# A change to a kernel

A Trainium2 kernel in raw Bass. Each change is traced through the code before it is run; then its result is given, and at the end why.

## The inputs

From the reference program:

~~~python
D_MODEL = 1024
BATCH = 1
SEQ = 256
DEPTH = 2
DEC_BATCH = 8
DEC_SEQ = 8
PAST_LEN = 2048
PAGE_SIZE = 128
N_MEM = 256
D_A = 512
K_A = 31
D_B = 1024
K_B = 4
H_B = 8
BW_B = D_B // H_B
LRU_C = 8.0
D_C = 512
H_C = 4
DH_C = D_C // H_C
N_BRANCH = 3
D_IN = 2 * D_A + 2 * D_B + D_C + N_BRANCH * D_MODEL
SPLITS = (2 * D_A, 2 * D_A + D_B, 2 * D_A + 2 * D_B, 2 * D_A + 2 * D_B + D_C)
D_FF = 2816
N_EXPERTS = 8
TOP_K = 2
D_FF_E = 2816
N_DENSE = (DEPTH + 1) // 2
N_MOE = DEPTH // 2
ALPHA = (2.0 * DEPTH) ** 0.25
BETA = (8.0 * DEPTH) ** -0.25
LN_EPS = 1e-5
kernel_name = 'hybrid_conv_rglru_memxattn_decoder_step'
~~~

The reference program's inputs, by name, type and shape:

~~~text
x_prompt: float32 [1, 256, 1024]
x_sample: float32 [8, 8, 1024]
state_conv_a: float32 [2, 8, 30, 512]
state_conv_b: float32 [2, 8, 3, 1024]
state_rglru: float32 [2, 8, 1024]
cache_mem_k: float32 [2, 8, 256, 4, 128]
cache_mem_v: float32 [2, 8, 256, 4, 128]
mem_prompt: float32 [1, 256, 1024]
w_in: float32 [2, 1024, 6656]
b_in: float32 [2, 6656]
w_conv_a: float32 [2, 31, 512]
b_conv_a: float32 [2, 512]
ln_a_g: float32 [2, 512]
ln_a_b: float32 [2, 512]
w_a_out: float32 [2, 512, 1024]
w_conv_b: float32 [2, 4, 1024]
b_conv_b: float32 [2, 1024]
w_rg_a: float32 [2, 8, 128, 128]
b_rg_a: float32 [2, 1024]
w_rg_x: float32 [2, 8, 128, 128]
b_rg_x: float32 [2, 1024]
lru_lambda: float32 [2, 1024]
w_b_out: float32 [2, 1024, 1024]
w_mem_kv: float32 [2, 1024, 1024]
w_c_out: float32 [2, 512, 1024]
w_mix_out: float32 [2, 1024, 1024]
ln1_g: float32 [2, 1024]
ln1_b: float32 [2, 1024]
w_ff_gate: float32 [1, 1024, 2816]
w_ff_up: float32 [1, 1024, 2816]
w_ff_down: float32 [1, 2816, 1024]
w_router: float32 [1, 1024, 8]
b_router: float32 [1, 8]
w_e_gate: float32 [1, 8, 1024, 2816]
w_e_up: float32 [1, 8, 1024, 2816]
w_e_down: float32 [1, 8, 2816, 1024]
ln2_g: float32 [2, 1024]
ln2_b: float32 [2, 1024]
~~~

## The kernel

This version passes the check below. Parts that the changes do not touch are left out, as marked.

~~~python
from contextlib import ExitStack
import concourse.bass as bass
from concourse import mybir
F32 = mybir.dt.float32
F32R = mybir.dt.float32r
I32 = mybir.dt.int32
U32 = mybir.dt.uint32
ALU = mybir.AluOpType
ACT = mybir.ActivationFunctionType
AX = mybir.AxisListType
P = 128
DEPTH = 2
D = 1024
KT = D // P
SEQ, DEC, DSEQ = 256, 8, 8
NSAMP = DEC * DSEQ
T = SEQ + NSAMP
TOK = [0, 128, T - 128]
DUP = 64
N_MEM = 256
D_A, K_A = 512, 31
D_B, K_B = 1024, 4
D_C, H_C = 512, 4
JA, JB, JC = D_A // P, D_B // P, D_C // P
D_IN = 2 * D_A + 2 * D_B + D_C + 3 * D
D_FF = 2816
FT = D_FF // P
NE = 8
CAP = T // 2
CAP_B = CAP - P
NO_ROW = 4096
ALPHA = (2.0 * DEPTH) ** 0.25
EPS = 1e-5
QSCALE = float(P) ** -0.5
LN_STEPS = len(TOK)
HIST = 1 + JB + 2 + JA
SLOTS = 6
E_SLOTS = 11
SPLITS = 3
AHEAD = 2
UNIT = 1024
SBUF_FIRST, SBUF_END = 16512, 229344
# ... lines 43 to 50 stand in the diff
SCORES = [0, 1, 2, 3, 8, 4, 5, 6, 7, 9]
BRANCHES = [(2, "yc"), (0, "ya"), (1, "yb")]
SEG_A = K_A - 1 + DSEQ
SEG_B = K_B - 1 + DSEQ
LEN_A = K_A - 1 + SEQ + DEC * SEG_A
LEN_B = K_B - 1 + SEQ + DEC * SEG_B
_c = 0
COL = {}
for _name, _n in (("b_in", D_IN // P), ("w_conv_a", JA * K_A), ("b_conv_a", JA), ("ln_a_g", JA), ("ln_a_b", JA),
                  ("w_conv_b", JB * K_B), ("b_conv_b", JB), ("b_rg_a", JB), ("b_rg_x", JB), ("ln1_g", JB),
                  ("ln1_b", JB), ("ln2_g", JB), ("ln2_b", JB), ("lam", JB)):
    COL[_name] = _c
    _c += _n
NCOL = _c
PAIR = 2 * UNIT
CHUNKS = [[2 * j, 2 * j + 1] for j in range(5)] + [[FT // 2 - 1]]
NJ = len(CHUNKS)
POSITIONS = []
for _j, _pairs in enumerate(CHUNKS):
    POSITIONS += [("gate", _f) for _f in _pairs] + [("up", _f) for _f in _pairs]
    POSITIONS += [("down", _f) for _f in (CHUNKS[_j - 1] if _j else [])]
POSITIONS += [("down", _f) for _f in CHUNKS[-1]]
NPOS = len(POSITIONS)
HI_A, ALL_B, LO_A = slice(0, P), slice(P, CAP), slice(CAP + CAP_B, 2 * CAP)
GROUPS = P // CAP_B
D_OF = D // GROUPS
AT = {_key: _n for _n, _key in enumerate(POSITIONS)}
MID = 3 * len(CHUNKS[0])
SLOT_OF = [1, 2, 3, 4] + (NJ - 2) * [0, 1, 2, 3, 4, 5] + [1, 2, 3, 0, 5]
RING_ROW = {_s: _n for _n, _s in enumerate(dict.fromkeys(SLOT_OF))}
E_RING = 6
SPLIT_AHEAD, LOAD_AHEAD, LATER = 5, 10, 2
BANK_G, BANK_U, BANK_T, BANK_X, BANK_D, BANK_DB = 0, 1, 2, 3, 4, 6
# ... lines 84 to 98 left out
assert sorted(LAST_LOADS + FIRST_LOADS) == list(range(NPOS)) and len(TURN_LOADS) == NPOS
assert sorted(m - NPOS for m in TURN_LOADS if m >= NPOS) == FIRST_LOADS
assert len(SLOT_OF) == NPOS
assert all(m - before_in_slot(m) >= SPLIT_AHEAD for m in range(NPOS))
ZA_U, ZA_G, ZB, ZG, ZQ, ZM = 0, JA, 2 * JA, 2 * JA + JB, 2 * JA + 2 * JB, 2 * JA + 2 * JB + JC
class Tile:
    def __init__(self, bank, use):
        self.bank, self.use, self.done = bank, use, None
class Plan:
# ... lines 108 to 122 left out
    def step(self, closes=(), unit=None, split=False):
        self.steps += 1
        for key in closes:
            if key not in self.tiles:
                self.tile(*key)
            self.tiles[key].done = self.steps
        if unit is not None:
            self.unit_of[unit] = len(self.unit_done)
            if split:
                self.split[len(self.unit_done)] = len(self.split)
            self.unit_done.append(self.steps)
# ... lines 134 to 147 left out
def make_plan():
    p = Plan()
    for l in range(DEPTH):
# ... lines 151 to 176 left out
        first = p.unit_of[l, "zb", 0]
        for b in range(DEC):
            p.stands_at[p.unit_of[l, "zb", b]] = first + 2 * b
            p.stands_at[p.unit_of[l, "ck", b]] = first + 2 * b + 1
        p.next_bank = turns_of[2]
        for n in range(JB):
            p.step([(l, "zg", n)], (l, "zg", n), split=True)
        for n in range(H_C + 1):
            p.step([(l, "pt", n)])
        for h in range(H_C):
            p.tile(l, "o", h)
        others = [(p.next_bank + n) % BANKS for n in range(4)]
        for n, key in enumerate(ATTEND):
            p.tile(l, *key, bank=others[n % 4])
        p.step([(l, "o", h) for h in range(H_C)])
        for key in ATTEND:
            if key[0] == "ob":
                for n in range(4):
                    p.step([(l, *key)] if n == 3 else [], (l, "cv", 4 * key[1] + n))
            elif key[0] == "g":
                p.step([(l, *key)], (l, *key), split=True)
            else:
                p.step([(l, *key)])
        first = p.unit_of[l, "cv", 0]
        for n in range(KT):
            p.stands_at[p.unit_of[l, "cv", n]] = first + 2 * n
            p.stands_at[p.unit_of[l, "g", 2, n]] = first + 2 * n + 1
        for br, y in BRANCHES:
            for n in range(KT if br != 2 else 0):
                p.step([(l, "g", br, n)], (l, "g", br, n), split=True)
            for n in range(KT):
                if y == "yb":
                    p.step([(l, y, n)], (l, y, n), split=True)
# ... lines 210 to 215 stand in the diff
        p.rows(l, "mix", KT)
        for k in range(KT):
            p.step([(l, "xt", k)])
        if l % 2 == 0:
            for f in range(0, FT, 2):
                for w in "gu":
                    for n in (f, f + 1):
                        p.step([(l, w, n)], (l, w, n), split=True)
            p.rows(l, "down", FT)
            for k in range(KT):
                p.step([(l, "xt2", k)])
    p.step([("router",)])
    p.step([("logits",)])
    p.step([("pos",)])
    p.loop_unit = len(p.unit_done)
    return p
def trunk(nc, x0, x0T, chan, rows, hist, stream, router_w, router_b, experts,
          y, o_a, o_b, o_h, o_k, o_v):
    plan = make_plan()
    n_units = plan.loop_unit
    assert stream.shape[0] == n_units
    with ExitStack() as ctx:
        sbuf_at = [SBUF_FIRST]
        def place(name, shape, at, dt=F32):
            return nc.alloc_sbuf_tensor_at(name, shape, dt, offset=at)
        def sb(name, shape, dt=F32):
            n = 4
            for d in shape[1:]:
                n *= d
            at = sbuf_at[0]
            sbuf_at[0] += (n + 31) // 32 * 32
            assert sbuf_at[0] <= SBUF_END, name
            return place(name, shape, at, dt)
# ... lines 249 to 264 left out
        ones = sb("ones", [P, P])
# ... lines 266 to 290 left out
        def cut(n, a=None):
            at = off[0]
            off[0] += n
            assert off[0] <= ARENA
            v = arena[:, at:at + n]
            return v.rearrange("p (a b) -> p a b", a=a) if a else v
        def cut_r(name, n, a):
            v = place(name, [P, a, n // a], arena_at + 4 * off[0], F32R)
            off[0] += n
            assert off[0] <= ARENA
# ... lines 301 to 309 left out
        sg = blocks_of(v, JA, T)
        v, sah = share(JA * T, ("sah", JA, T))
        ca = blocks_of(v, JA, T)
# ... lines 313 to 319 left out
        gz = blocks_of(v, KT, T)
        v = cut(KT * T)
        pp, mg = blocks_of(v, 10, N_MEM), blocks_of(v, KT, T)
# ... lines 323 to 336 left out
        hist_a = gg_flat[:, 0:JA * DEC * (K_A - 1)].rearrange("p (a b c) -> p a b c", a=JA, b=DEC)
        tail_a = sa_flat[:, 0:JA * 9 * (K_A - 1)].rearrange("p (a b c) -> p a b c", a=JA, b=9)
# ... lines 339 to 433 left out
        conv_a_tap = sem("conv_a_tap")
        negmax = sem("negmax")
        probs = sem("probs")
        dev_ready = sem("dev_ready")
# ... lines 438 to 448 left out
        def tile_of(*key):
            return plan.tiles[key]
        def bank(*key):
            return psum[:, plan.tiles[key].bank, :]
        mem_units = [plan.unit_of[l, "mem", n] for l in range(DEPTH) for n in range(2)]
        def filled(eng, *key):
            eng.wait_ge(mm_done, plan.tiles[key].done)
        def emptied(eng, *key):
            t = plan.tiles[key]
            eng.wait_ge(evac[t.bank], t.use + 1)
        def frees(ins, *key):
            ins.then_inc(evac[plan.tiles[key].bank], 1)
        def take(eng, *key):
            t = plan.tiles[key]
            if t.use:
                eng.wait_ge(evac[t.bank], t.use)
# ... lines 465 to 488 left out
        def near(u, step):
            return (plan.split[u] < sum(done <= step for done in split_steps) + AHEAD and
                    u < sum(done <= step for done in plan.unit_done) + SLOTS)
# ... lines 492 to 497 left out
        def seg_a(j, k, n):
            return ua[:, j, K_A - 1 + SEQ:LEN_A].rearrange("p (b s) -> p b s", b=DEC)[:, :, k:k + n]
# ... lines 500 to 532 left out
        def layer_norm_std(act, n, l=None, name=None, ahead=None):
            act.wait_ge(eps_ready, 1)
            act.activation(turn_top[0:1], ones[0:1, 0:1], ACT.Sqrt)
            if name:
                for c in range(2):
                    filled(act, l, name, 4 + c)
# ... lines 539 to 620 left out
        def _(pool):
            pool.dma_start(par[:], chan.rearrange("l p c -> p l c")).then_inc(par_in, 16)
            pool.memset(ones[:], 1.0).then_inc(const_step, 1)
# ... lines 624 to 632 left out
            pool.affine_select(out=upper[:], in_=ones[:], compare_op=ALU.is_gt, fill=0.0, base=0,
                               pattern=[[1, P]], channel_multiplier=-1).then_inc(const_ready, 1)
            for l in range(DEPTH):
                if l:
                    pool.wait_ge(xn_ready, LN_STEPS * 2 * l)
                pool.dma_start(small[:], hist[l, :, JA * DEC * (K_A - 1):]).then_inc(hist_small_in, 16)
                pool.dma_start(gg_flat[:, 0:JA * DEC * (K_A - 1)], hist[l, :, 0:JA * DEC * (K_A - 1)])\
# ... lines 640 to 644 left out
                pool.memset(ua[:, :, 0:K_A - 1], 0.0).then_inc(hist_ready, 1)
                pool.memset(qpad[:], 0.0).then_inc(hist_ready, 1)
                pool.wait_ge(hist_in, 16 * (l + 1))
                for j in range(JA):
                    pool.tensor_copy(seg_a(j, 0, K_A - 1), hist_a[:, j]).then_inc(hist_ready, 1)
# ... lines 650 to 655 left out
                for n in range(H_C):
                    emptied(pool, l, "k", n)
                for n in range(2):
                    emptied(pool, l, "v", n)
# ... lines 660 to 666 left out
                for j in range(JA):
                    pool.tensor_copy(tail_a[:, j, 0, :], ua[:, j, SEQ:SEQ + K_A - 1]).then_inc(tails_ready, 1)
                    pool.tensor_copy(tail_a[:, j, 1:9, :], seg_a(j, DSEQ, K_A - 1)).then_inc(tails_ready, 1)
                pool.wait_ge(tails_ready, 2 * (JA + JB) * l + 2 * JA)
                pool.dma_start(o_a[l], sa_flat[:, 0:JA * 9 * (K_A - 1)]).then_inc(tail_a_out, 16)
                for j in range(JB):
                    emptied(pool, l, "zb", j)
# ... lines 674 to 730 left out
        def _(act):
# ... lines 732 to 734 left out
            def split_for(step):
                while queue and near(queue[0], step):
                    make_hi(act, queue.pop(0))
            for _ in range(10):
                act.sem_inc(act_placed, 1)
            make_hi(act, queue.pop(0))
            for k in range(KT):
                act.wait_ge(xt_in[k // 4], 16)
                act.copy(xTh[:, k], cb[:, k]).then_inc(xth_ready, 1)
                if k == 3:
                    make_hi(act, queue.pop(0))
            make_hi(act, queue.pop(0))
            split_for(tile_of(0, "za", 0).done)
# ... lines 748 to 752 left out
            def one_ahead():
                if queue:
                    make_hi(act, queue.pop(0))
            def turned_hi(l, name, ln, first):
                for k in range(KT):
                    if k % 2 == 0:
                        filled(act, l, name, k)
                        if k >= 3:
                            act.wait_ge(xtl_ready, first + k - 2)
                        frees(act.activation(xaff[:, k % 3], bank(l, name, k)[:, 0:T], ACT.Identity,
                                             scale=col(l, ln + "_g", k), bias=col(l, ln + "_b", k)), l, name, k)
                    emptied(act, l, name, k)
                    act.copy(xTh[:, k], xaff[:, k % 3]).then_inc(xth_ready, 1)
                    if k == 3:
                        split_for(tile_of(l, name, 0).done)
            def made(*key):
                split_for(tile_of(*key).done)
                filled(act, *key)
# ... lines 771 to 773 left out
            for l in range(DEPTH):
                for n in range(JA):
# ... lines 776 to 781 left out
                    frees(act.activation(sg[:, n], bank(l, "za", 2 * n + 1)[:, 0:T], ACT.Sigmoid,
                                         bias=col(l, "b_in", ZA_G + n)), l, "za", 2 * n + 1)
                split_for(tile_of(l, "q", 0).done)
                act.wait_ge(hist_ready, HIST * l + 1 + JB + 2)
                for n in range(JC):
# ... lines 787 to 789 left out
                    frees(ident_bias(qT[:, n], bank(l, "q", n)[:, 0:T], b), l, "q", n)
                for n in range(H_C):
                    made(l, "k", n)
                    frees(act.copy(kT[:, n], bank(l, "k", n)[:, 0:N_MEM]), l, "k", n)
                for n in range(2):
                    made(l, "v", n)
                    frees(act.copy(vm[:, n], bank(l, "v", n)), l, "v", n)
                def exponentials(n):
                    key = (l, "ps", n) if n < 8 else (l, "ss", n - 8)
                    split_for(tile_of(*key).done)
                    act.wait_ge(negmax, 10 * l + SCORES.index(n) + 1)
                    frees(act.activation(pp[:, n], bank(*key)[:, 0:N_MEM], ACT.Exp, bias=stat[:, 20 + n:21 + n],
                                         scale=QSCALE, accum_out=stat[:, 30 + n:31 + n]), *key)
                for n in range(JB):
                    for m in {5: (0, 1), 6: (2, 3), 7: (8, )}.get(n, ()):
                        exponentials(m)
                    made(l, "zb", n)
                    b = col(l, "b_in", ZB + n)
                    ident_bias(zb[:, n, K_B - 1:K_B - 1 + SEQ], bank(l, "zb", n)[:, 0:SEQ], b)
                    frees(ident_bias(seg_b(n, K_B - 1, DSEQ), samp(bank(l, "zb", n)[:, SEQ:T]), b), l, "zb", n)
                act.wait_ge(hist_ready, HIST * (l + 1))
                for n in range(JB):
                    if n == 0:
                        split_for(tile_of(l, "zg", 0).done)
                        for m in (4, 5, 6, 7, 9):
                            exponentials(m)
                    made(l, "zg", n)
                    frees(act.activation(gg[:, n], bank(l, "zg", n)[:, 0:T], ACT.Gelu_apprx_tanh,
                                         bias=col(l, "b_in", ZG + n)), l, "zg", n)
                for n in range(H_C + 1):
                    made(l, "pt", n)
                    frees(act.copy(pT[:, n], bank(l, "pt", n)), l, "pt", n)
                def gates_of(br, n, before):
                    made(l, "g", br, n)
                    if before:
                        emptied(act, l, before, n)
                    frees(act.activation(gz[:, n], bank(l, "g", br, n)[:, 0:T], ACT.Sigmoid,
                                         bias=col(l, "b_in", ZM + KT * br + n)), l, "g", br, n)
                split_for(tile_of(l, "g", 2, 0).done)
                act.wait_ge(kv_out, 32 * (l + 1))
                for n in range(H_C):
                    made(l, "o", n)
                    act.copy(oTh[:, n, 0:SEQ], bank(l, "o", n)[:, 0:SEQ]).then_inc(oh_ready, 1)
                for key in ATTEND:
                    if key[0] == "ob":
                        made(l, *key)
                        frees(act.copy(obs[:, key[1]], bank(l, *key)), l, *key)
                    elif key[0] == "ot":
                        made(l, *key)
# ... lines 839 to 848 stand in the diff
                                   bias=col(l, "ln_a_b", n)).then_inc(lna_sig, 1)
                split_for(tile_of(l, "yc", 3).done)
                for n in range(JA):
                    act.wait_ge(lna_done, JA * l + n + 1)
                    act.copy(sah[:, n], sa[:, n]).then_inc(sah_ready, 1)
                split_for(tile_of(l, "yc", KT - 1).done)
                act.wait_ge(spl_ready, 1)
                act.wait_ge(meml_ready, 2 * (l + 1))
                for n in range(JB):
                    made(l, "rg", n)
                    frees(act.activation(rr[:, n], bank(l, "rg", n)[:, 0:T], ACT.Sigmoid,
                                         bias=col(l, "b_rg_a", n)), l, "rg", n)
                act.wait_ge(conv_a_tap, K_A * (l + 1))
                act.wait_ge(tails_ready, 2 * (JA + JB) * (l + 1))
                for n in range(JB):
                    made(l, "rg", JB + n)
                    frees(act.activation(ig[:, n], bank(l, "rg", JB + n)[:, 0:T], ACT.Sigmoid,
                                         bias=col(l, "b_rg_x", n)), l, "rg", JB + n)
                for n in range(JB):
                    emptied(act, l, "rg", n)
                    act.activation(aa[:, n], rr[:, n], ACT.Exp,
                                   scale=spl[:, JB * l + n:JB * l + n + 1]).then_inc(a_ready, 1)
                for n in range(KT):
                    gates_of(0, n, "yc")
                    for m in range(2 * n, min(2 * n + 2, JB)):
                        act.wait_ge(a_ready, JB * l + m + 1)
                        act.activation(rr[:, m], rr[:, m], ACT.Tanh,
                                       scale=spl[:, JB * l + m:JB * l + m + 1]).then_inc(tanh_done, 1)
                for u in range(2):
                    split_for(tile_of(l, "ya", 2 * u + 1).done)
                    act.wait_ge(a2_ready, 4 * l + 2 * u + 2)
                    act.activation(rr[:, 4 * u:4 * u + 4], rr[:, 4 * u:4 * u + 4], ACT.Sqrt, scale=-1.0)\
                       .then_inc(root_ready, 1)
                split_for(tile_of(l, "ya", 5).done)
                split_for(tile_of(l, "ya", 7).done)
# ... lines 884 to 887 left out
                for n in range(KT):
                    split_for(tile_of(l, "yb", n).done)
                    act.wait_ge(mg_ready, KT * l + n + 1)
                    act.copy(merged[:, n, HEAD:2 * T], mg[:, n, 0:SEQ]).then_inc(mgh_ready, 1)
                    act.copy(merged[:, n, TAIL:HEAD], mg[:, n, SEQ:T]).then_inc(mgh_ready, 1)
                split_for(last_rows(l, "mix", KT))
                layer_norm_std(act, 2 * l, l, "mix", one_ahead)
                if l % 2 == 0:
                    turned_hi(l, "xt", "ln1", KT)
                    for f in range(FT):
                        split_for(tile_of(l, "g", f).done)
                        filled(act, l, "g", f)
                        if f >= 2:
                            emptied(act, l, "g", f - 2)
                        act.activation(dsig[:, f % 2], bank(l, "g", f)[:, 0:T], ACT.Sigmoid).then_inc(dsig_ready, 1)
                        if f:
                            split_for(tile_of(l, "u", f - 1).done)
                            emptied(act, l, "u", f - 1)
                            hidden_hi(f - 1)
                    split_for(tile_of(l, "u", FT - 1).done)
                    emptied(act, l, "u", FT - 1)
                    hidden_hi(FT - 1)
                    split_for(last_rows(l, "down", FT))
                    layer_norm_std(act, 2 * l + 1, l, "down", one_ahead)
                    turned_hi(l, "xt2", "ln2", 2 * KT)
                else:
                    for k in range(KT):
                        filled(act, l, "xt", k)
                        frees(scaled(xT[:, k], l, "xt", "ln1", k), l, "xt", k)
            expert_hi(act, 0)
            filled(act, "router")
            frees(act.copy(lgT[0:NE], bank("router")[0:NE, 0:T]), "router")
# ... lines 920 to 931 left out
            def turn(i, big):
                act.activation(turn_top[0:1], ones[0:1, 0:1], ACT.Sigmoid)
# ... lines 934 to 982 left out
        def _(dve):
# ... lines 984 to 990 left out
            def mac(out, in0, scalar, in1):
                return dve.scalar_tensor_tensor(out=out, in0=in0, scalar=scalar, in1=in1, op0=ALU.mult, op1=ALU.add)
            def over(v, n):
                return v.unsqueeze(1).to_broadcast([P, n, v.shape[-1]])
# ... lines 995 to 1009 left out
            def gain_bias(n, v, ahead=()):
                dve.wait_ge(xn_ready, 3 * (n + 1))
                dve.wait_ge(ln_in, 16 * (n + 1))
                for t in range(3):
                    if t < len(ahead):
                        split_at(*ahead[t])
# ... lines 1016 to 1021 left out
            def turned_lo(l, name, ln, first):
# ... lines 1023 to 1026 left out
                for k in range(KT):
                    filled(dve, l, name, k)
                    if k % 2:
                        if k >= 3:
                            dve.wait_ge(xtl_ready, first + k - 2)
                        frees(dve.tensor_scalar(xaff[:, k % 3], bank(l, name, k)[:, 0:T], col(l, ln + "_g", k),
# ... lines 1033 to 1035 left out
                    if k == 4:
                        split_at(l, name, 0)
                low(KT - 1)
            def residual(n, l, name):
                for order, t in enumerate(TURN):
                    for c in range(2):
                        m = 2 * t + c
                        filled(dve, l, name, m)
# ... lines 1044 to 1046 left out
                        frees(dve.scalar_tensor_tensor(out=x[at, t, 512 * c:512 * c + 512],
# ... lines 1048 to 1050 left out
                    for c in range(2):
                        emptied(dve, l, name, 2 * t + c)
# ... lines 1053 to 1058 left out
                if queue:
                    make_lo(dve, queue.pop(0))
# ... lines 1061 to 1067 left out
            def split_for(step):
                while queue and near(queue[0], step):
                    make_lo(dve, queue.pop(0))
            def split_at(*key):
                split_for(tile_of(*key).done)
            make_lo(dve, queue.pop(0))
            for k in range(KT):
                dve.wait_ge(xth_ready, k + 1)
                dve.tensor_tensor(xTl[:, k], cb[:, k], xTh[:, k].bitcast(F32), ALU.subtract).then_inc(xtl_ready, 1)
                if k == 3:
                    make_lo(dve, queue.pop(0))
            make_lo(dve, queue.pop(0))
# ... lines 1080 to 1101 left out
            for l in range(DEPTH):
                def conv_b(j):
                    emptied(dve, l, "zb", j)
                    for k in range(K_B):
                        w = col(l, "w_conv_b", K_B * j + k)
                        for out, in_ in ((cb[:, j, 0:SEQ], zb[:, j, k:k + SEQ]),
                                         (samp(cb[:, j, SEQ:T]), seg_b(j, k, DSEQ))):
                            if k == 0:
                                ins = dve.tensor_scalar(out, in_, w, col(l, "b_conv_b", j), ALU.mult, ALU.add)
                            else:
                                ins = mac(out, in_, w, out)
                        if k < K_B - 1:
                            link(ins)
                        else:
                            ins.then_inc(conv_b_done, 1)
                dve.wait_ge(hist_ready, HIST * (l + 1))
                for j in range(JA):
# ... lines 1119 to 1125 left out
                    split_at(l, "za", 2 * j + 1)
                    filled(dve, l, "za", 2 * j)
                    emptied(dve, l, "za", 2 * j + 1)
                    b = col(l, "b_in", ZA_U + j)
                    z = bank(l, "za", 2 * j)
                    dve.scalar_tensor_tensor(out=ua[:, j, K_A - 1:K_A - 1 + SEQ], in0=z[:, 0:SEQ], scalar=b,
                                             in1=sg[:, j, 0:SEQ], op0=ALU.add, op1=ALU.mult).then_inc(glu_done, 1)
                    dve.wait_ge(glu_done, 2 * (JA * l + j) + 1)
                    dve.scalar_tensor_tensor(out=seg_a(j, K_A - 1, DSEQ), in0=samp(z[:, SEQ:T]), scalar=b,
                                             in1=samp(sg[:, j, SEQ:T]), op0=ALU.add, op1=ALU.mult)\
                       .then_inc(glu_done, 1)
                    dve.wait_ge(glu_done, 2 * (JA * l + j + 1))
                    frees(dve.tensor_scalar(ca[:, j, 0:SEQ], ua[:, j, 0:SEQ], col(l, "w_conv_a", K_A * j),
                                            col(l, "b_conv_a", j), ALU.mult, ALU.add), l, "za", 2 * j)
                    ins = dve.tensor_scalar(samp(ca[:, j, SEQ:T]), seg_a(j, 0, DSEQ), col(l, "w_conv_a", K_A * j),
                                            col(l, "b_conv_a", j), ALU.mult, ALU.add)
                ins.then_inc(conv_a_tap, 1)
                def tap(k):
                    dve.wait_ge(conv_a_tap, K_A * l + k)
                    for j in range(JA):
                        w = col(l, "w_conv_a", K_A * j + k)
                        mac(ca[:, j, 0:SEQ], ua[:, j, k:k + SEQ], w, ca[:, j, 0:SEQ])
                        ins = mac(samp(ca[:, j, SEQ:T]), seg_a(j, k, DSEQ), w, samp(ca[:, j, SEQ:T]))
                    ins.then_inc(conv_a_tap, 1)
                def largest(n):
                    key = (l, "ps", n) if n < 8 else (l, "ss", n - 8)
                    filled(dve, *key)
# ... lines 1153 to 1155 left out
                def probabilities():
                    for n in range(2, 10):
                        emptied(dve, *((l, "ps", n) if n < 8 else (l, "ss", n - 8)))
                    link(dve.reciprocal(stat[:, 40:50], stat[:, 30:40]))
                    for n in range(10):
                        dve.tensor_scalar(pp[:, n], pp[:, n], stat[:, 40 + n:41 + n], None, ALU.mult)\
                           .then_inc(probs, 1)
                passed = ([(l, "q", n) for n in range(JC)] + [(l, "k", n) for n in range(H_C)] +
                          [(l, "v", c) for c in range(4)] + [(l, "zb", n) for n in range(JB)] +
                          [(l, "zg", n) for n in range(JB)])
                after = {(l, "zb", 4): [0, 1], (l, "zb", 5): [2, 3], (l, "zb", 6): [8], (l, "zg", 0): [4, 5, 6, 7, 9]}
                taps = list(range(1, K_A))
                for key in passed:
                    split_for(plan.unit_done[plan.unit_of[key]])
                    for n in after.get(key, ()):
                        largest(n)
                    if key == (l, "zg", 5):
                        probabilities()
                    if key not in ((l, "zb", 4), (l, "zb", 5), (l, "zg", 0), (l, "zg", 5)):
                        tap(taps.pop(0))
                for _ in range(TAPS_FIRST):
                    tap(taps.pop(0))
                def samples_lo(q):
                    dve.wait_ge(oh_ready, (H_C + 2) * l + H_C + q + 1)
                    frees(dve.tensor_tensor(four_samples(oTl, q), diagonal(bank(l, "ot", q)),
                                            four_samples(oTh, q).bitcast(F32), ALU.subtract), l, "ot", q)
                blocks_b = list(range(JB))
                for n in range(KT):
                    split_at(l, "g", 2, n)
                    if n == 1:
                        tap(taps.pop(0))
                        samples_lo(0)
                    for _ in range((2, 1, 1)[n] if n < 3 else 0):
                        if taps:
# ... lines 1190 to 1208 stand in the diff
                dve.wait_ge(lna_norm, l + 1)
                dve.wait_ge(tail_a_out, 16 * (l + 1))
# ... lines 1211 to 1229 stand in the diff
                    dve.tensor_tensor(sal[:, j], sa[:, j], sah[:, j].bitcast(F32), ALU.subtract)\
                       .then_inc(sal_ready, 1)
                def add_gated(br, yk, n, done):
                    filled(dve, l, yk, n)
                    emptied(dve, l, "g", br, n)
                    frees(dve.tensor_tensor(part[:, n % 2], bank(l, yk, n)[:, 0:T], gz[:, n], ALU.mult), l, yk, n)
                    emptied(dve, l, yk, n)
                    dve.tensor_tensor(mg[:, n], mg[:, n], part[:, n % 2], ALU.add).then_inc(done, 1)
                first = slice(SEQ, T, DSEQ)
                split_at(l, "rg", 2 * JB - 1)
                for n in range(KT):
                    split_at(l, "g", 0, n)
                    if n < 4:
                        p2 = slice(2 * n, 2 * n + 2)
                        dve.wait_ge(a_ready, JB * l + 2 * n + 2)
                        link(dve.tensor_tensor(w_b[:, p2], aa[:, p2], aa[:, p2], ALU.mult))
                    if 1 <= n < 5:
                        p2 = slice(2 * n - 2, 2 * n)
                        dve.wait_ge(tanh_done, JB * l + 2 * n)
                        dve.scalar_tensor_tensor(out=rr[:, p2], in0=w_b[:, p2], scalar=1.0, in1=rr[:, p2],
                                                 op0=ALU.add, op1=ALU.mult).then_inc(a2_ready, 1)
                    if n >= 4:
                        p2 = slice(2 * n - 8, 2 * n - 6)
                        for m in (2 * n - 8, 2 * n - 7):
                            emptied(dve, l, "rg", JB + m)
                        link(dve.tensor_tensor(ig[:, p2], ig[:, p2], cb[:, p2], ALU.mult))
                link(dve.tensor_tensor(h0[:], h0[:], aa[:, :, first], ALU.mult))
                dve.memset(aa[:, :, first], 0.0)
                link(dve.memset(aa[:, :, 0:1], 0.0))
                for u in range(4):
                    split_at(l, "ya", 2 * u + 1)
                    if u < 2:
                        p4 = slice(4 * u, 4 * u + 4)
# ... lines 1263 to 1273 left out
                for n in range(JB):
                    split_at(l, "g", 1, n // 2)
# ... lines 1276 to 1280 left out
                for n in range(JB):
                    split_at(l, "g", 1, 3 + (n + 1) // 2)
# ... lines 1283 to 1286 left out
                for n in range(KT):
                    split_at(l, "g", 1, n)
                dve.wait_ge(mg_part, KT * (l + 1))
                def merged_lo(n):
                    dve.wait_ge(mgh_ready, 2 * (KT * l + n + 1))
                    dve.wait_ge(mg_ready, KT * l + n + 1)
                    dve.tensor_tensor(merged[:, n, 0:SEQ], mg[:, n, 0:SEQ], merged[:, n, HEAD:2 * T].bitcast(F32),
                                      ALU.subtract)
                    dve.tensor_tensor(merged[:, n, SEQ:T], mg[:, n, SEQ:T], merged[:, n, TAIL:HEAD].bitcast(F32),
                                      ALU.subtract).then_inc(mgl_ready, 1)
                for n in range(KT):
                    split_at(l, "yb", n)
# ... lines 1299 to 1304 left out
                split_for(last_rows(l, "mix", KT))
# ... lines 1306 to 1308 left out
                if l % 2 == 0:
# ... lines 1310 to 1312 left out
                    for f in range(FT):
                        split_at(l, "g", f)
                        dve.wait_ge(dsig_ready, f + 1)
                        frees(dve.tensor_tensor(dlin[:, f % 2], bank(l, "g", f)[:, 0:T], dsig[:, f % 2], ALU.mult),
                              l, "g", f)
                        emptied(dve, l, "g", f)
                        split_at(l, "u", f)
                        filled(dve, l, "u", f)
                        if f >= 2:
                            dve.wait_ge(dhl_ready, f - 1)
                        frees(dve.tensor_tensor(dh[:, f % 2], bank(l, "u", f)[:, 0:T], dlin[:, f % 2], ALU.mult),
                              l, "u", f)
                        emptied(dve, l, "u", f)
# ... lines 1326 to 1329 left out
                    split_for(last_rows(l, "down", FT))
# ... lines 1331 to 1334 left out
            for k in range(KT):
                filled(dve, DEPTH - 1, "xt", k)
# ... lines 1337 to 1346 left out
            filled(dve, "logits")
            frees(dve.tensor_tensor(lg[:], bank("logits")[:, 0:3 * NE].rearrange("p (t e) -> p t e", t=3), over(brow, 3),
                                    ALU.add), "logits")
            emptied(dve, "logits")
# ... lines 1351 to 1359 left out
            lanes = over(iota[:, 0:NE], 3)
# ... lines 1361 to 1375 left out
            filled(dve, "pos")
# ... lines 1377 to 1379 left out
            frees(dve.tensor_copy(count[:], bank("pos")[:, 3 * NE:4 * NE]), "pos")
# ... lines 1381 to 1383 left out
            def sizes():
                emptied(dve, "pos")
# ... lines 1386 to 1423 left out
            def turn(i, big):
                def gate_chunk(j):
# ... lines 1426 to 1430 left out
                    sg = sg_e if big else h_b
                    dve.tensor_tensor(sg[:, 0:w], psum[:, BANK_G, 0:w], sg[:, 0:w], ALU.mult)\
# ... lines 1433 to 1491 left out
            for m, t in enumerate(TURN):
# ... lines 1493 to 1498 left out
                mac(x[:, t, :], x[:, t, :], mv[:, t, 2:3], lnp[:, 1, :]).then_inc(x_ready, 1)
        @block.tensor
        def _(pe):
            def product(out, lhs, rhs, k, n, **kw):
                return pe.matmul(out, lhs, rhs, start=(k == 0), stop=(k == n - 1), **kw)
            def step(ins):
                ins.then_inc(mm_done, 1)
            def blocks(key, hi, lo, width, kt=KT, unit=None, turned=None):
                h, low = (v.rearrange("p (k n) -> p k n", n=P) for v in (unit or parts(pe, *key)))
                take(pe, *key)
# ... lines 1509 to 1516 left out
            def rows_of(l, name, nk, both, made):
# ... lines 1518 to 1532 left out
                for k in range(nk - LAST):
                    made(k)
                    for t in TURN:
                        if k == 0:
                            for c in range(2):
                                take(pe, l, name, 2 * t + c)
# ... lines 1539 to 1548 left out
            def turn_x(l, name, n):
                for m, t in enumerate(TURN):
# ... lines 1551 to 1554 left out
                    for k in range(KT):
                        if t == TURN[-1] and k == KT // 2:
                            pe.wait_ge(xn_ready, 3 * (n - 1) + m + 1)
                        if m == 0:
                            take(pe, l, name, k)
# ... lines 1560 to 1564 left out
            for l in range(DEPTH):
# ... lines 1566 to 1572 left out
                for c in range(4):
                    h, low = parts(pe, l, "v", c)
                    for m in range(2):
                        if c == 0:
                            take(pe, l, "v", m)
# ... lines 1578 to 1584 left out
                for n in range(JC):
                    emptied(pe, l, "q", n)
                    emptied(pe, l, "k", n)
                for q in range(2):
# ... lines 1589 to 1592 left out
                    take(pe, l, "ss", q)
                    for h in range(H_C):
                        for n, b in enumerate(four):
                            ins = product(bank(l, "ss", q)[32 * n:32 * n + 32, 0:N_MEM],
# ... lines 1597 to 1599 left out
                    for b in four:
                        h, t = b // 2, b % 2
                        take(pe, l, "ps", b)
# ... lines 1603 to 1606 left out
                for n in range(H_C + 1):
                    take(pe, l, "pt", n)
# ... lines 1609 to 1615 left out
                for n in range(H_C + 1):
                    emptied(pe, l, "pt", n)
                for m in range(2):
                    emptied(pe, l, "v", m)
                for h in range(H_C):
                    take(pe, l, "o", h)
                    for m in range(2):
                        ins = product(bank(l, "o", h)[:, 0:SEQ], vm[:, m, P * h:P * h + P],
                                      pT[:, h, N_MEM * m:N_MEM * m + SEQ], m, 2)
                step(ins)
                def attend(q):
                    four = range(4 * q, 4 * q + 4)
                    w = [weights(pe, l, "cv", b).rearrange("p (m c) -> p m c", m=2) for b in four]
                    take(pe, l, "ob", q)
                    for m in range(2):
                        for n, b in enumerate(four):
                            c = 2 * P * m + 32 * b
                            ins = product(bank(l, "ob", q)[32 * n:32 * n + 32, :], pT[:, H_C, c:c + 32], w[n][:, m], m, 2)
                            if m:
                                step(ins)
                def samples_turned(q):
                    emptied(pe, l, "ob", q)
                    take(pe, l, "ot", q)
                    for h in range(H_C):
                        ins = pe.transpose(bank(l, "ot", q)[:, 120 * h:120 * h + P], obs[:, q, P * h:P * h + P], ident[:])
                    step(ins)
                for key in ATTEND:
                    if key[0] == "ob":
                        attend(key[1])
                    elif key[0] == "ot":
                        samples_turned(key[1])
                    elif key[0] == "g":
                        blocks((l, *key), xTh, xTl, T)
                    elif key[0] == "mean":
                        pe.wait_ge(conv_a_tap, K_A * (l + 1))
                        take(pe, l, "mean", 0)
# ... lines 1652 to 1663 stand in the diff
                    if br == 1:
                        pe.wait_ge(hgl_ready, JB * (l + 1))
                        for n in range(KT):
                            blocks((l, "yb", n), hgh, hgl, T)
                        continue
                    if br == 2:
                        for h in range(H_C):
                            emptied(pe, l, "o", h)
                        for q in range(2):
                            emptied(pe, l, "ot", q)
                    else:
                        pe.wait_ge(sal_ready, JA * (l + 1))
                    hi, lo = (oTh, oTl) if br == 2 else (sah, sal)
                    for n in range(KT):
                        if n % 2 == 0:
# ... lines 1679 to 1684 stand in the diff
                            if n % JB == 0:
                                w = weights(pe, l, "rg", n // JB)
                            take(pe, l, "rg", n)
                            j = n % JB
                            step(pe.matmul(bank(l, "rg", n)[:, 0:T], w[:, P * j:P * j + P], cb[:, j],
                                           start=True, stop=True))
                rows_of(l, "mix", KT, merged, lambda k: pe.wait_ge(mgl_ready, KT * l + k + 1))
                turn_x(l, "xt", 2 * l + 1)
                if l % 2 == 0:
                    for f in range(0, FT, 2):
                        for w in "gu":
                            for n in (f, f + 1):
                                blocks((l, w, n), xTh, xTl, T, turned=KT if (w, n) == ("g", 0) else None)
                    rows_of(l, "down", FT, hidden, lambda f: pe.wait_ge(dhl_ready, f + 1))
                    turn_x(l, "xt2", 2 * l + 2)
            pe.wait_ge(router_in, 32)
            take(pe, "router")
            for k in range(KT):
                emptied(pe, DEPTH - 1, "xt", k)
                ins = product(bank("router")[0:NE, 0:T], wr[:, k], xT[:, k], k, KT)
            step(ins)
            take(pe, "logits")
            emptied(pe, "router")
            for t, r0 in enumerate(TOK):
                ins = pe.transpose(bank("logits")[:, NE * t:NE * t + NE], lgT[0:NE, r0:r0 + P], ident[0:NE, 0:NE])
            step(ins)
            take(pe, "pos")
            pe.wait_ge(hit_ready, 1)
            pe.matmul(bank("pos")[:, 0:4 * NE], upper[:], hit[:].rearrange("p t e -> p (t e)"), start=True, stop=False,
                      skip_group_check=True)
            for s in range(3):
                ins = pe.matmul(bank("pos")[:, NE * (s + 1):4 * NE].rearrange("p (t e) -> p t e", e=NE), ones[:],
                                hit[:, s].unsqueeze(1).to_broadcast([P, 3 - s, NE]), start=False, stop=s == 2,
                                skip_group_check=True)
            step(ins)
            def choose(i, chosen):
                pe.wait_ge(pick_ready, i * 3 + 3)
                for t in range(3):
                    product(chosen[:, 0:3], pick[:, t, 0:P], values[:, t, :], t, 3)
                for t in range(3):
                    for g in range(GROUPS):
                        ins = product(chosen[CAP_B * g:CAP_B * g + CAP_B, 3:6], pick[:, t, P:CAP], values[:, t, :],
# ... lines 1727 to 1741 left out
            for b, k0, nk in XT_TILES:
                for k in range(k0, k0 + nk):
                    c = CAP * (k - k0)
                    for t in range(3):
                        ins = product(psum[:, b, c:c + CAP], x[:, t, P * k:P * k + P], pick[:, t, :], t, 3)
                ins.then_inc(xt_done, 1)
            choose(0, psum[:, BANK_T, 0:6])
            def turn(i, big):
# ... lines 1750 to 1823 left out
                with pe.Fori(0, NJ - 2) as j:
                    at, done = i * NPOS + j * MID, i * NJ + j
                    pe.wait_ge(gated_done, done + 1)
                    into("gate", 1, BANK_G, at, lambda: turn_hidden(4, done + 1))
                    if big:
                        pe.wait_ge(idx_done, i + 2)
                        into_b("gate", 1, BANK_X)
                        pe.wait_ge(htl_done, done + 1)
# ... lines 1832 to 1835 left out
                    else:
                        pe.wait_ge(htl_done, done + 1)
# ... lines 1838 to 1876 left out
def _mix_units(a, l):
# ... lines 1878 to 1887 left out
    gate = [win[ZM + KT * br:ZM + KT * br + KT] for br in range(3)]
# ... lines 1889 to 1896 left out
def kernel(**inputs):
# ... lines 1898 to 1917 left out
    outs = {"y": (T, D), "o_a": (DEPTH, P, JA * 9 * (K_A - 1)), "o_b": (DEPTH, P, JB * 9 * (K_B - 1)),
# ... lines 1919 to 1924 left out
    ca = r["o_a"].reshape(DEPTH, P, JA, 9, K_A - 1).transpose(0, 3, 4, 2, 1).reshape(DEPTH, 9, K_A - 1, D_A)
# ... lines 1926 to 1930 left out
    return (y[:SEQ].reshape(1, SEQ, D), y[SEQ:].reshape(DEC, DSEQ, D), ca[:, :1], cb[:, :1], h[:, :1], mk, mv,
            ca[:, 1:], cb[:, 1:], h[:, 1:])
~~~

## The check

Each version is built for the chip and then run in the instruction-level simulator with its race detector on. The run must end, and the outputs must be finite and agree with the reference within bounds. A version can fail by a data race, a semaphore race, a deadlock, NaN or inf, wrong values, a read of memory that it has not written, or a refusal by the build. The simulator fills memory that was never written with NaN and refuses most reads of bytes that still belong to an earlier tile. The race detector takes semaphore waits and drains, with what follows from them, as order. Queue order serves between TensorE's matmuls and transposes, except in the row-tile case below; on another engine it does not order a compute instruction's write after an earlier compute instruction's read, whatever the distance. It also counts as data races, when nothing orders them, two engines on one PSUM bank and 32-partition quadrant, reads included; two matmuls from different row tiles of one tiling mode into one bank and quadrant; and two Pool instructions in which different Q7 cores both read or both write the same 16 partitions, the cores being counted from each operand's start partition. A wait on an engine's compute instruction covers its earlier compute instructions. Most reads of SBUF or PSUM bytes last written under another tensor's name are refused, padding included.

## Change 1, to the kernel above

~~~diff
--- before.py
+++ after.py
@@ -43,8 +43,8 @@
 BANKS = 8
 TURN = (2, 0, 1)
 ATTEND = [("ob", 0), ("g", 2, 0), ("g", 2, 1), ("ot", 0), ("g", 2, 2), ("g", 2, 3), ("ob", 1), ("g", 2, 4),
-          ("mean", 0), ("g", 2, 5), ("ot", 1), ("g", 2, 6), ("g", 2, 7), ("var", 0)]
-MEAN_AFTER = 4
+          ("g", 2, 5), ("ot", 1), ("g", 2, 6), ("g", 2, 7), ("mean", 0)]
+VAR_AFTER = 3
 TAIL, HEAD = T, T + NSAMP
 LAST = 3
 TAPS_FIRST = 1
@@ -210,6 +210,8 @@
                 elif n % 2 == 0:
                     p.step([(l, y, n)])
                     p.step([(l, y, n + 1)], (l, y, n // 2), split=True)
+                    if y == "yc" and n == VAR_AFTER - 1:
+                        p.step([(l, "var", 0)])
             if br == 2:
                 for n in range(2 * JB):
                     p.step([(l, "rg", n)], (l, "rg", n // JB) if n % JB == JB - 1 else None)
@@ -839,10 +841,10 @@
                         act.copy(four_samples(oTh, key[1]), diagonal(bank(l, *key))).then_inc(oh_ready, 1)
                     elif key[0] == "g":
                         gates_of(2, key[2], None)
+                split_for(tile_of(l, "yc", 1).done)
                 made(l, "var", 0)
                 frees(act.activation(dev, bank(l, "var", 0)[:, 0:T], ACT.Sqrt, scale=1.0 / D_A,
                                      bias=eps_c[:, 0:1]), l, "var", 0)
-                split_for(tile_of(l, "yc", 1).done)
                 act.wait_ge(lna_norm, l + 1)
                 for n in range(JA):
                     act.activation(sg[:, n], ca[:, n], ACT.Sigmoid, scale=col(l, "ln_a_g", n),
@@ -1190,19 +1192,28 @@
                             tap(taps.pop(0))
                     if 2 <= n < KT:
                         conv_b(blocks_b.pop(0))
-                    if n == MEAN_AFTER + 1:
-                        filled(dve, l, "mean", 0)
-                        dve.wait_ge(conv_a_tap, K_A * (l + 1))
-                        frees(mac(ca[:], over(bank(l, "mean", 0)[:, 0:T], JA), -1.0 / D_A, ca[:]), l, "mean", 0)
-                        emptied(dve, l, "mean", 0)
-                        dve.tensor_tensor(sg[:], ca[:], ca[:], ALU.mult).then_inc(dev_ready, 1)
                 for n in range(H_C):
                     dve.wait_ge(oh_ready, (H_C + 2) * l + n + 1)
                     frees(dve.tensor_tensor(oTl[:, n, 0:SEQ], bank(l, "o", n)[:, 0:SEQ], oTh[:, n, 0:SEQ].bitcast(F32),
                                             ALU.subtract), l, "o", n)
                 samples_lo(1)
+                filled(dve, l, "mean", 0)
+                dve.wait_ge(conv_a_tap, K_A * (l + 1))
+                frees(mac(ca[:], over(bank(l, "mean", 0)[:, 0:T], JA), -1.0 / D_A, ca[:]), l, "mean", 0)
+                emptied(dve, l, "mean", 0)
+                dve.tensor_tensor(sg[:], ca[:], ca[:], ALU.mult).then_inc(dev_ready, 1)
                 split_at(l, "yc", 1)
                 conv_b(blocks_b.pop(0))
+                split_at(l, "yc", 3)
+                def gated_c(n):
+                    split_at(l, "yc", n)
+                    filled(dve, l, "yc", n)
+                    emptied(dve, l, "g", 2, n)
+                    frees(dve.tensor_tensor(mg[:, n], bank(l, "yc", n)[:, 0:T], gz[:, n], ALU.mult), l, "yc", n)
+                conv_b(blocks_b.pop(0))
+                assert not blocks_b and not taps
+                for n in range(VAR_AFTER + 1):
+                    gated_c(n)
                 emptied(dve, l, "var", 0)
                 link(dve.reciprocal(dev, dev))
                 dve.tensor_tensor(ca[:], ca[:], over(dev, JA), ALU.mult).then_inc(lna_norm, 1)
@@ -1211,19 +1222,13 @@
                 for j in range(JA):
                     dve.tensor_scalar(sa[:, j], ca[:, j], col(l, "ln_a_g", j), col(l, "ln_a_b", j),
                                       ALU.mult, ALU.add).then_inc(sa_lin, 1)
-                split_at(l, "yc", 3)
+                split_at(l, "yc", 5)
                 for j in range(JA):
                     dve.wait_ge(sa_lin, JA * l + j + 1)
                     dve.wait_ge(lna_sig, JA * l + j + 1)
                     dve.tensor_tensor(sa[:, j], sa[:, j], sg[:, j], ALU.mult).then_inc(lna_done, 1)
-                split_at(l, "yc", 5)
-                conv_b(blocks_b.pop(0))
-                assert not blocks_b and not taps
-                for n in range(KT):
-                    split_at(l, "yc", n)
-                    filled(dve, l, "yc", n)
-                    emptied(dve, l, "g", 2, n)
-                    frees(dve.tensor_tensor(mg[:, n], bank(l, "yc", n)[:, 0:T], gz[:, n], ALU.mult), l, "yc", n)
+                for n in range(VAR_AFTER + 1, KT):
+                    gated_c(n)
                 for j in range(JA):
                     dve.wait_ge(sah_ready, JA * l + j + 1)
                     dve.wait_ge(lna_done, JA * l + j + 1)
@@ -1652,12 +1657,12 @@
                         for j in range(JA):
                             ins = product(bank(l, "mean", 0)[:, 0:T], ones[:], ca[:, j], j, JA)
                         step(ins)
-                    else:
-                        pe.wait_ge(dev_ready, l + 1)
-                        take(pe, l, "var", 0)
-                        for j in range(JA):
-                            ins = product(bank(l, "var", 0)[:, 0:T], ones[:], sg[:, j], j, JA)
-                        step(ins)
+                def variance():
+                    pe.wait_ge(dev_ready, l + 1)
+                    take(pe, l, "var", 0)
+                    for j in range(JA):
+                        ins = product(bank(l, "var", 0)[:, 0:T], ones[:], sg[:, j], j, JA)
+                    step(ins)
                 for br, yk in BRANCHES:
                     for n in range(KT if br != 2 else 0):
                         blocks((l, "g", br, n), xTh, xTl, T)
@@ -1679,6 +1684,8 @@
                             h, low = parts(pe, l, yk, n // 2)
                         half = slice(512 * (n % 2), 512 * (n % 2) + 512)
                         blocks((l, yk, n), hi, lo, T, kt=4, unit=(h[:, half], low[:, half]))
+                        if br == 2 and n == VAR_AFTER:
+                            variance()
                     if br == 2:
                         pe.wait_ge(conv_b_done, JB * (l + 1))
                         for n in range(2 * JB):
~~~

### Trace

1. The diff, hunk by hunk.
   - Constants: `ATTEND` loses `("var", 0)`, `("mean", 0)` moves to its end, and `VAR_AFTER = 3` replaces `MEAN_AFTER`.
   - Plan: a step closing `(l, "var", 0)` is added after the yc 2/yc 3 pair.
   - ACT: `split_for(tile_of(l, "yc", 1).done)` moves above the var evacuation into `dev`.
   - DVE: the mean subtraction (`ca`, `sg`, `dev_ready`) moves after `samples_lo(1)`. `split_at(l, "yc", 3)`, the last `conv_b` and `gated_c(0..3)` move ahead of `emptied(dve, l, "var", 0)`.
   - DVE: `split_at(l, "yc", 5)` now stands before the `lna_done` loop, and `gated_c(4..7)` follows that loop.
   - PE: `variance()` runs after yc 3 instead of inside the `ATTEND` loop.

2. Plan against PE order. `n == VAR_AFTER - 1` is n = 2, so the plan steps yc 2, yc 3, var, yc 4. PE calls `variance()` after `blocks` for n == 3, which gives the same order. `step` creates a missing tile with `self.tile(*key)`, so var exists with a bank and use. The numbering agrees.

3. PSUM banks. `ATTEND` has 13 keys. With `others[n % 4]`: ob0 0, g0 1, g1 2, ot0 3, g2 0, g3 1, ob1 2, g4 3, g5 0, ot1 1, g6 2, g7 3, mean 0. If tiles placed with an explicit bank leave the rotation alone (the allocator's lines are left out), yc 0 to yc 3 follow mean, ot1, g6 and g7. Var then takes the bank of o 0, yc 4 to 6 those of o 1 to 3, and yc 7 that of yc 0. Could PE starve on one of these? Mean is freed by the DVE mac, ot1 by `samples_lo(1)`, g6 and g7 by ACT gates, o by the oTl subtractions, and yc 0 by `gated_c(0)`. None of those waits on the tile that then takes the bank, or on a later one. Every reuse goes through `take`, so no bank is shared unordered.

4. Mean on DVE. Are all taps done first? `passed` has 4+4+4+8+8 = 28 keys, of which 4 are skipped, so 24 taps; `TAPS_FIRST` makes 25, n == 1 makes 26, and (2, 1, 1) makes 30. That is taps 1 to 30, and `conv_a_tap` reaches 31(l+1). PE waits for that and fills mean; DVE waits for `filled`, rewrites `ca`, waits on its own evacuation through `emptied`, then writes `sg`. The read after write on `ca` is closed by that wait; the Trainium skill's Vector page says that issue order alone does not make such a read safe.

5. conv_b count. Blocks at n = 2..7 are 6, one follows `split_at(l, "yc", 1)`, one follows `split_at(l, "yc", 3)`: 8 = JB, so the assert holds.

6. Var on ACT, PE and DVE. PE waits `dev_ready` at l+1, which DVE raises before its first yc work. ACT fills `dev` from var; DVE passes `emptied(dve, l, "var", 0)` and raises `lna_norm`. `sg` is overwritten by ACT only after `lna_norm`, which follows var's evacuation and so PE's reads. This order holds.

7. Weight splits around yc, which are shared by ACT (`make_hi`) and DVE (`make_lo`). `near(u, step)` admits u when `plan.split[u] < count + 2`, where count is the number of split units done by `step`. Let yc unit 0 have split index s. Units 1, 2, 3 are s+1, s+2, s+3. The rg units are not split, so g(0,0) is s+4 and g(0,1) is s+5.
   - `split_for(yc 1)`: count s+1, admits up to s+2.
   - `split_for(yc 3)` or var: count s+2, admits up to s+3.
   - `split_for(yc 5)`: count s+3, admits up to s+4, which is g(0,0).
   - `split_for(yc 7)`: count s+4, admits up to s+5.

   The second bound for g(0,0): its unit number is yc unit 2 plus 4 (unit 3, two rg units, then g), below unit 2 plus 1 plus `SLOTS` = 6. It does not exclude g(0,0).

8. First new split place: DVE `split_at(l, "yc", 3)` needs the lo half of s+3. Does ACT make that hi half without DVE? ACT's `made(l, "var", 0)` calls `split_for` before `filled`, which admits s+3. The slot, one of `SPLITS = 3`, was last used by s, so PE must finish yc 1; that needs banks freed by mean and ot1, both already released by DVE. This one closes.

9. Second place: DVE `split_at(l, "yc", 5)` now comes before the loop with `.then_inc(lna_done, 1)`. It admits s+4, so DVE runs `make_lo` for g(0,0) there. When does ACT make that hi half? The ACT text after `lna_sig` is `split_for(tile_of(l, "yc", 3).done)`, then `act.wait_ge(lna_done, JA * l + n + 1)` with `act.copy(sah[:, n], sa[:, n])` for n = 0..3, then `split_for(tile_of(l, "yc", KT - 1).done)`. The earlier calls stop at s+3. Thus hi of g(0,0) is produced only by the yc 7 call, after all four `lna_done` waits.

10. Trip for l = 0. DVE finishes the four `sa_lin` instructions and enters `split_at` for yc 5. The lo of g(0,0) is the weight less its hi half, as `xTl` is `cb` less `xTh` behind `xth_ready`; `make_lo`'s body is left out, but its operand is what ACT's `make_hi` writes. DVE therefore stands until hi s+4 exists. ACT has made s+3, finished the sigmoids and stands at `lna_done >= 1`. `lna_done` is 0, since its only shown producer is the DVE loop behind the stalled split. Each stands behind the other.

11. Can another engine break this? PE may complete yc 4 to 7 where banks allow, but it raises neither `lna_done` nor the hi semaphore. Both engine streams are in program order, so ACT cannot reach the later `split_for`. In the old text DVE called `split_at(l, "yc", 3)` before the `lna_done` loop, matching ACT's level of s+3, and yc 5 only after it. The swap removed that match.

12. Remaining places. `gated_c(4..7)` sits after `lna_done`, with `filled` and `emptied` waits intact. The `sal` loop still waits `sah_ready` and `lna_done`. Neither adds a fault.

13. Weighing. The bank rotation, tap count, mean and variance order all hold. The early DVE split of g(0,0) closes a cycle: DVE waits for ACT's hi half, ACT waits for `lna_done` from DVE. It depends on no timing and is met in layer 0, before any output of the trunk is complete. The forecast is a deadlock.

Verdict before the run: it deadlocks (chance of passing: 4 in 100).

### Result

The version deadlocked.

~~~text
DeadlockException: Deadlock detected!
simulate(): machine quiescent with 28 timeline(s) still parked — deadlock:
  core 0 I-1961: parked on SemWait { wait: SyncWait { sync_type: semaphore, id: 209, ant_name: Some("h_ready"), wait_mode: sem_ge_imm, wait_value: Some(4), wait_reg: None }, receive_overhead_ns: 35 }
  core 0 I-2434: parked on SemWait { wait: SyncWait { sync_type: semaphore, id: 204, ant_name: Some("lna_done"), wait_mode: sem_ge_imm, wait_value: Some(1), wait_reg: None }, receive_overhead_ns: 8 }
  core 0 I-247: parked on SemWait { wait: SyncWait { sync_type: semaphore, id: 139, ant_name: Some("mm_done"), wait_mode: sem_ge_imm, wait_value: Some(94), wait_reg: None }, receive_overhead_ns: 0 }
  core 0 I-5012: parked on SemWait { wait: SyncWait { sync_type: semaphore, id: 166, ant_name: Some("hi_done"), wait_mode: sem_ge_imm, wait_value: Some(49), wait_reg: None }, receive_overhead_ns: 7 }
[cut]
~~~

## Trying a fix

Steps 9 and 10 found it: I-2434 is ACT at `lna_done` 1, and I-5012 likely DVE at `hi_done` 49, the hi half of g(0,0). The list is cut. `split_at(l, "yc", 5)` must follow the `lna_done` loop, which leaves ACT's order alone.

~~~diff
--- before.py
+++ after.py
@@ -1223,9 +1223,9 @@
                     dve.tensor_scalar(sa[:, j], ca[:, j], col(l, "ln_a_g", j), col(l, "ln_a_b", j),
                                       ALU.mult, ALU.add).then_inc(sa_lin, 1)
-                split_at(l, "yc", 5)
                 for j in range(JA):
                     dve.wait_ge(sa_lin, JA * l + j + 1)
                     dve.wait_ge(lna_sig, JA * l + j + 1)
                     dve.tensor_tensor(sa[:, j], sa[:, j], sg[:, j], ALU.mult).then_inc(lna_done, 1)
+                split_at(l, "yc", 5)
                 for n in range(VAR_AFTER + 1, KT):
                     gated_c(n)
~~~

DVE now raises all four `lna_done` counts before it needs the hi half of g(0,0). ACT can then copy `sah` and reach its yc 7 split, whose slot needs only yc 3 from PE. The earlier DVE split at yc 3 stays matched by ACT's call before var. No count or space total changes. The remaining risk is a second fault from the moved mean, `dev` or `mg` writes, since the arena's placement is partly left out; it weighs little. Chance of passing: 86 in 100.

The patched version passed the check.

The pass confirms that moving `split_at(l, "yc", 5)` behind the `lna_done` loop cures the fault; the patched version was not run on a chip. It gives up only that early split. "Must follow" is too strong: by the printed code ACT could instead call `split_for` for yc 5 before its `lna_done` waits, untested here. The engine of I-5012 rested on left-out lines. "Needs only yc 3" is true of g(0,0) alone: ACT's yc 7 call also admits g(0,1), split index s+5, and if the three split slots are reused in turn, as step 8 takes it, that one takes the slot of s+2 and needs yc 5 from PE, which waits for nothing that the four `lna_done` waits of ACT hold back.

## Why change 1 failed

The rule: a `make_lo` asked for ahead must not stand before an increment for which the engine making its hi half still waits. It follows from `near` with `AHEAD` 2 and from program order on each engine. Before the change DVE asked only for yc 3 ahead of the `lna_done` loop, the level ACT had reached. A chip would hang too (not run): the waits cannot be met, a cause of hangs that the Trainium skill's page on debugging hangs lists.

The trace in hindsight. The forecast was right, by the true cause. Steps 9 and 10 decided it, and they hold. Recounted: 24+1+1+4 taps are 30, conv_b blocks 6+1+1 are 8, and the `near` levels s+2, s+3, s+4 and s+5 hold. Step 3's rotation, step 8's split slots and step 10's operand of `make_lo` rested on left-out lines. The parked `hi_done` wait bears out step 10. The patched version, which keeps the moved mean, variance and `gated_c`, settles the doubts of steps 3 to 6 for the check.

To carry over. When a call that works ahead on a shared queue moves across a semaphore increment, recount which unit it now admits, and check that the engine making that unit's first half gets there without waiting for that increment.
